# A change to a kernel

A Trainium2 kernel in Tile. Each change is traced through the code before it is run; then its result is given, and at the end why.

## The inputs

From the reference program:

~~~python
D_MODEL = 1024
BATCH = 1
SEQ = 256
DEPTH = 1
CHUNK = 64
N_META = 16
Q_BLOCK = 128
HEAD_DIM = 64
N_HEADS_FOX = 8
N_HEADS_SB = 8
WIDTH_FOX = N_HEADS_FOX * HEAD_DIM
WIDTH_SB = N_HEADS_SB * HEAD_DIM
D_FF = 2816
CONV_WIDTH = 3
EPS = 1e-6
SPLIT_SIZES = (WIDTH_FOX, WIDTH_FOX, WIDTH_FOX, N_HEADS_FOX,
               WIDTH_SB, WIDTH_SB, WIDTH_SB, D_MODEL, D_MODEL)
PROJ_WIDTH = sum(SPLIT_SIZES)
SPLIT_POINTS = tuple(sum(SPLIT_SIZES[:i + 1]) for i in range(len(SPLIT_SIZES) - 1))
PLE_DIM = 256
N_DIFF_HEADS = 8
DIFF_HEAD_DIM = 64
DIFF_V_DIM = 2 * DIFF_HEAD_DIM
N_RET_HEADS = 4
RET_KEY_DIM = 128
RET_VAL_DIM = 2 * RET_KEY_DIM
D_FF_2 = 4 * D_MODEL
RET_CHUNK = 128
DIFF_QK_W = N_DIFF_HEADS * 2 * DIFF_HEAD_DIM
DIFF_V_W = N_DIFF_HEADS * DIFF_V_DIM
RET_QK_W = N_RET_HEADS * RET_KEY_DIM
RET_V_W = N_RET_HEADS * RET_VAL_DIM
D_IN = sum(IN_SPLITS)
_drawn_inputs = setup_inputs
def setup_inputs(seed=0):
    out = dict(first_inputs(seed))
    for name, value in second_inputs(seed + 1).items():
        if name != "x":
            out[name + "_2"] = value
    return out
def setup_inputs(seed=0):
    import zlib
    import numpy as np
    out = dict(_drawn_inputs(seed))
    spreads = {}
    factors = {'conv_b': 3.039,
     'g_mix_2': 5.298,
     'lam_q1_2': 200.0,
     'lam_k1_2': 5.993,
     'lam_q2_2': 40.84,
     'lam_k2_2': 23.877,
     'g_diff_sub_2': 190.3,
     'g_ret_sub_2': 37.996,
     'g_mlp_2': 13.837,
     'g_ple_2': 200.0,
     'w_ple_gate_2': 31.568,
     'p_2': 8.0,
     'w_ple_2': 8.0}
    for name, (base, spread) in spreads.items():
        noise = np.random.default_rng([zlib.crc32(name.encode()), seed]).standard_normal(out[name].shape)
        drawn = base * np.exp(spread * noise) if base else spread * noise
        out[name] = __import__('jax').numpy.asarray(drawn.astype(out[name].dtype))
    for name, factor in factors.items():
        out[name] = (out[name] * factor).astype(out[name].dtype)
    return out
~~~

## The kernel

This version passes the check below. Parts that the changes do not touch are left out, as marked.

~~~python
from contextlib import ExitStack
import numpy as np
import concourse.bass as bass
import concourse.bass_isa as bass_isa
import concourse.tile as tile
from concourse import mybir
from concourse._compat import with_exitstack
F32 = mybir.dt.float32
F32R = mybir.dt.float32r
BF16 = mybir.dt.bfloat16
AF = mybir.ActivationFunctionType
ALU = mybir.AluOpType
AX = mybir.AxisListType
PSUM = bass.MemoryType.PSUM
P = 128
D = 1024
KD = D // P
L1 = 272
T0 = 14
NQ = L1 - T0
N2 = 256
FF1 = 2816
# ... lines 23 to 25 left out
EPS = 1e-6
NEG = -1.0e30
BIG = 2.0 ** 120
LAM_INIT = 0.2
SLAB = 8 * 264
SIGMOID = "sigmoid_and_others"
EXP_LN = "natural_log_exp_and_others"
AHEAD = 2
RAW = 5
WARM = 10
TOK1 = ((0, 128), (128, 128), (256, 16))
TOKQ = ((0, 86), (86, 86), (172, 86))
TOK2 = ((0, 128), (128, 128))
def f32(ap):
    return ap.bitcast(F32)
class Weights:
    def __init__(self, nc, raw, hi, lo, plan):
        self.nc, self.rawp, self.hip, self.lop = nc, raw, hi, lo
        self.plan = plan
        self.raw, self.parts = {}, {}
        self.loaded = 0
        self.units = 0
        self.todo = []
        self.at = 0
        self.share = self.lows = 0
    def load(self, upto):
        while self.loaded < min(upto, 2 * len(self.plan)):
            i, half = divmod(self.loaded, 2)
            src, nk, ncol = self.plan[i]
            k0, k1 = (nk // 2, nk) if half else (0, nk // 2)
            t = self.rawp.tile([P, SLAB // 2], F32, tag="raw", name="raw")
            v = t[:, :(k1 - k0) * ncol].rearrange("p (k c) -> p k c", k=k1 - k0)
            self.nc.sync.dma_start(v, src[k0 * P:k1 * P, :].rearrange("(k p) c -> p k c", p=P))
            self.raw[self.loaded] = t
            self.loaded += 1
    def split_unit(self):
# ... lines 62 to 64 left out
        _, nk, ncol = self.plan[i]
        if half == 0:
            self.parts[i] = (self.hip.tile([P, SLAB], F32R, tag="whi", name="whi"),
                             self.lop.tile([P, SLAB], F32R, tag="wlo", name="wlo"))
        hi, lo = self.parts[i]
# ... lines 70 to 76 left out
    def finish(self):
        for lo, w, hi in self.todo:
            self.lows += 1
            eng = self.nc.gpsimd if self.share and self.lows % self.share == 0 else self.nc.vector
            eng.tensor_tensor(lo, w, f32(hi), ALU.subtract)
        self.todo = []
        self.load(self.units + RAW)
    def start(self, n=None):
        lead = self.units - 2 * self.at
        for _ in range(min(2 * AHEAD - lead, n or (2 if lead < 2 else 1))):
            self.split_unit()
    def pump(self, n=None):
        self.start(n)
        self.finish()
    def next(self):
        i = self.at
        while self.units < 2 * (i + 1):
            self.split_unit()
            self.finish()
        self.at = i + 1
        _, nk, ncol = self.plan[i]
        hi, lo = self.parts.pop(i)
        return (hi[:, :nk * ncol].rearrange("p (k c) -> p k c", k=nk),
                lo[:, :nk * ncol].rearrange("p (k c) -> p k c", k=nk))
class Side:
    def __init__(self):
        self.evacs, self.first = [], []
        self.active, self.queue = [], []
        self.clock = 0
        self.due = 0
    def add(self, gen, gap=2.0):
        self.queue.append((gen, gap))
    @staticmethod
    def step(gens):
        keep = []
        for g in gens:
            try:
                next(g)
                keep.append(g)
            except StopIteration:
                pass
        return keep
    def evac(self):
        self.first = self.step(self.first)
        keep = []
        for stage, g in sorted(self.evacs, key=lambda e: e[0]):
            if self.step([g]):
                keep.append((stage + 1, g))
        self.evacs = keep
    def tick(self):
        self.clock += 1
        self.active = self.step(self.active)
        if self.queue and self.clock >= self.due:
            g, gap = self.queue.pop(0)
            self.due = max(self.due + gap, self.clock + gap - 0.75)
            self.active += self.step([g])
    def flush(self):
        while self.evacs:
            self.evac()
    def drain(self):
        while self.queue or self.active:
            self.tick()
# ... lines 139 to 143 left out
):
    nc = tc.nc
    ctx.enter_context(tc.manual_schedule())
    cp = ctx.enter_context(tc.tile_pool(name="const", bufs=1))
    up = ctx.enter_context(tc.tile_pool(name="act", bufs=1))
    rawp = ctx.enter_context(tc.tile_pool(name="rawp", bufs=RAW))
    hip = ctx.enter_context(tc.tile_pool(name="hip", bufs=3))
    lop = ctx.enter_context(tc.tile_pool(name="lop", bufs=3))
    tp = ctx.enter_context(tc.tile_pool(name="tmp", bufs=2))
    sp = ctx.enter_context(tc.tile_pool(name="small", bufs=2))
    mmp = ctx.enter_context(tc.tile_pool(name="mm", bufs=4, space=PSUM))
    atp = ctx.enter_context(tc.tile_pool(name="at", bufs=4, space=PSUM))
    V, A, T, G = nc.vector, nc.scalar, nc.tensor, nc.gpsimd
    w_in, w_in_2 = w_in[0], w_in_2[0]
    plan = []
    def cols(w, c0, n, k0=0, nk=KD):
        plan.append((w[k0 * P:(k0 + nk) * P, c0:c0 + n], nk, n))
    def all_cols(w, c0, width, step=256, nk=KD):
        for c in range(c0, c0 + width, step):
            cols(w, c, step, 0, nk)
# ... lines 164 to 196 left out
    side = Side()
    def unit(tag, dtype=F32, shape=(P, KD, N2)):
        return up.tile(list(shape), dtype, tag=tag, name=tag)
    tab = cp.tile([P, 256], F32, name="tab")
    ident, ntri = tab[:, 0:128], tab[:, 128:256]
    misc = unit("ple", shape=(P, 2048))
    grow = misc[:, 0:512].rearrange("p (a c) -> p a c", a=4)
    gc = cp.tile([P, 256], F32, name="gc")
# ... lines 205 to 229 left out
    dist = cp.tile([P, 384], F32, name="dist")
    G.dma_start(dist, table[:, 1092:1476])
    bf = cp.tile([8, 1], F32, name="bf")
    G.dma_start(bf, b_forget.rearrange("a h -> h a"))
    lamv = cp.tile([1, 4, 64], F32, name="lamv")
    for i, ap in enumerate((lam_q1, lam_q2, lam_k1, lam_k2)):
        G.dma_start(lamv[:, i, :], ap)
    ones = cp.tile([P, P], F32, name="ones")
    nones = cp.tile([P, P], F32, name="nones")
    ss0 = cp.tile([P, 3], F32, name="ss0")
    epsc = cp.tile([P, 1], F32, name="epsc")
    ccol = cp.tile([P, 3, 8], F32, name="ccol")
    identb = cp.tile([P, P], BF16, name="identb")
    maskb = cp.tile([P, 2, 418], BF16, name="maskb")
# ... lines 244 to 250 left out
    def bank(pool, tag):
        return pool.tile([P, 512], F32, tag=tag, name=tag)
    def at():
        return bank(atp, "at")
    def mm():
        return bank(mmp, "mm")
    def mul(o, a, b):
        V.tensor_tensor(o, a, b, ALU.mult)
    def add(o, a, b):
        V.tensor_tensor(o, a, b, ALU.add)
    def stt(o, a, s, b, op0=ALU.mult, op1=ALU.mult):
        V.scalar_tensor_tensor(out=o, in0=a, scalar=s, in1=b, op0=op0, op1=op1)
    def split(hi, lo, src):
        A.activation(hi, src, AF.Copy)
        V.tensor_tensor(lo, src, f32(hi), ALU.subtract)
    def split_gain(hi, lo, src, g):
        A.activation(hi, src, AF.Identity, scale=g)
        stt(lo, src, g, f32(hi), ALU.mult, ALU.subtract)
    def mm3(ps, sh, sl, mh, ml, first, last, part=None):
        if part != 1:
            T.matmul(ps, sh, mh, start=first, stop=False)
            T.matmul(ps, sl, mh, start=False, stop=False)
        if part != 0:
            T.matmul(ps, sh, ml, start=False, stop=last)
    def feat_tile(ps, W, c, m, X, k, kx, s0, n, first, last, part=None):
        mm3(ps[:m, :n], W[0][:, k, c:c + m], W[1][:, k, c:c + m],
            X[0](kx)[:, s0:s0 + n], X[1](kx)[:, s0:s0 + n], first, last, part)
    def chunks(hi, lo):
        return (lambda k: hi[:, k, :]), (lambda k: lo[:, k, :])
    def rstd_narrow(ss, rows, c, invn, cap=False):
        y0 = sp.tile([P, 16], F32, tag="ny", name="ny")[:rows, :c]
        t = sp.tile([P, 16], F32, tag="nt", name="nt")[:rows, :c]
        y = sp.tile([P, 16], F32, tag="nr", name="nr")[:rows, :c]
        hv = sp.tile([P, 16], F32, tag="nh", name="nh")[:rows, :c]
        if cap:
            v = sp.tile([P, 16], F32, tag="nv", name="nv")[:rows, :c]
            keep = sp.tile([P, 16], F32, tag="nk", name="nk")[:rows, :c]
            V.tensor_scalar(out=keep, in0=ss, scalar1=BIG, scalar2=None, op0=ALU.is_lt)
            V.tensor_scalar(out=v, in0=ss, scalar1=BIG, scalar2=invn, op0=ALU.min, op1=ALU.mult)
            V.tensor_scalar(out=v, in0=v, scalar1=EPS, scalar2=None, op0=ALU.add)
            low = sp.tile([P, 16], F32, tag="nl", name="nl")[:rows, :c]
            V.tensor_scalar(out=low, in0=v, scalar1=2.0 ** 60, scalar2=None, op0=ALU.is_le)
            stt(keep, low, 2.0 ** -32, keep, ALU.max, ALU.mult)
            stt(v, low, 2.0 ** -64, v, ALU.max, ALU.mult)
            A.activation(y0, v, AF.Ln)
            V.tensor_scalar(out=hv, in0=v, scalar1=-0.5, scalar2=None, op0=ALU.mult)
        else:
            A.activation(y0, ss, AF.Ln, bias=epsc[:rows, 0:1], scale=invn)
            V.tensor_scalar(out=hv, in0=ss, scalar1=-0.5 * invn, scalar2=-0.5 * EPS, op0=ALU.mult,
                            op1=ALU.add)
        A.activation(y0, y0, AF.Exp, scale=-0.5)
        if c <= 3:
            for i in range(c):
                stt(t[:, i:i + 1], y0[:, i:i + 1], y0[:, i:i + 1], hv[:, i:i + 1])
        else:
            mul(t, y0, y0)
            mul(t, t, hv)
        stt(y, t, 1.5, y0, ALU.add, ALU.mult)
        if cap:
            mul(y, y, keep)
        return y
    class Sums:
        def __init__(self, toks, count=KD, new=None, acc=False, early=False):
            self.toks, self.left, self.ps, self.new = toks, count, None, new or at
            self.acc, self.early, self.held = acc, early, None
        def tile(self, n):
            if self.acc and self.held is None:
                self.held = tp_tile("acc", n)
                return self.held
            return tp_tile("sq", n)
        def columns(self, sq):
            first = self.ps is None
            if first:
                self.ps = self.new()
            for i, (t0, n) in enumerate(self.toks):
                T.matmul(self.ps[:n, i:i + 1], sq[:, t0:t0 + n], ones[:, 0:1],
                         start=first and i == 0, stop=self.left == 0, skip_group_check=True)
        def add(self, sq):
            self.left -= 1
            if self.acc and self.left:
                if sq is not self.held:
                    add(self.held, self.held, sq)
                if self.left == 1 and self.early:
                    self.columns(self.held)
                return
            if self.acc and not self.early:
                self.columns(self.held)
            self.columns(sq)
        def rstd(self, invn=1.0 / D):
            rows = max(n for _, n in self.toks)
            n = len(self.toks)
            return rstd_narrow(self.ps[:rows, :n], rows, n, invn)
    def bcast(ps, y, toks):
        for i, (t0, n) in enumerate(toks):
            T.matmul(ps[:, t0:t0 + n], y[0:n, i:i + 1].to_broadcast([n, P]), ident[0:n, 0:n],
                     start=True, stop=True)
    def tp_tile(tag, n):
        if tag == "acc":
            return tp.tile([P, NQ], F32, tag="acc", name="acc", bufs=2)[:, :n]
        if n <= L1:
            return tp.tile([P, L1], F32, tag="s", name=tag, bufs=8)[:, :n]
        return tp.tile([P, 418], F32, tag="b", name=tag, bufs=7)[:, :n]
    def period(gen=None, finish=True):
        ws.start()
        side.evac()
        if gen is not None:
            side.evacs.append((0, gen))
        side.tick()
        if finish:
            ws.finish()
    def feat_tiles(slabs, X, s0, n):
        for _ in range(slabs):
            W = ws.next()
            for c in range(0, W[0].shape[2] - W[0].shape[2] % P, P):
                yield lambda ps, k, nk, part=None, W=W, c=c: feat_tile(
                    ps, W, c, P, X, k, k, s0, n, k == 0, k == nk - 1, part)
    def token_tiles(slabs, X):
        for _ in range(slabs):
            W = ws.next()
            for t in range(2):
                yield lambda ps, k, nk, W=W, ts=slice(t * P, (t + 1) * P): mm3(
                    ps[:, 0:256], X[0](k)[:, ts], X[1](k)[:, ts], W[0][:, k, :], W[1][:, k, :],
                    k == 0, k == nk - 1)
    def linear(tiles, nk, evac, wave=0, make=None, sums=None, after=None, settle=9, hold=0):
        j = 0
        if wave:
            for _ in range(settle):
                if side.evacs:
                    side.evac()
            got = [next(tiles) for _ in range(wave)]
            pss = [mm() for _ in got]
            sqs = []
            for k in range(nk):
                if make is not None:
                    sqs.append(make(k))
                for part in ((0, 1) if make is not None else (None,)):
                    for ps, f in zip(pss, got):
                        f(ps, k, nk, part)
                if sums is not None and k:
                    sums.add(sqs[k - 1])
                if k == nk - 2:
                    side.flush()
            if sums is not None:
                sums.add(sqs[nk - 1])
            if after is not None:
                side.first = side.step([after])
            for ps in pss:
                side.evacs.append((0, evac(ps, j)))
                side.tick()
                if after is None:
                    ws.pump()
                j += 1
        for f in tiles:
            ps = mm()
            for k in range(nk):
                f(ps, k, nk)
                if k == 4 and side.first:
                    side.first = side.step(side.first)
            period(evac(ps, j), j + 1 != hold)
            j += 1
    def deep(groups, kall, X, n, evac, hold=False):
        side.flush()
        for g in range(groups):
            pss = [mm(), mm()]
            for k0 in range(0, kall, 8):
                W = ws.next()
                nk = min(8, kall - k0)
                for t in range(2):
                    for k in range(nk):
                        feat_tile(pss[t], W, t * P, P, X, k, k0 + k, 0, n,
                                  k0 + k == 0, k0 + k == kall - 1)
                    last = k0 + nk == kall
                    period(evac(pss[t], 2 * g + t) if last else None,
                           not hold or not last or 2 * g + t + 1 < 2 * groups)
    R = cp.tile([P, KD, NQ], F32, name="R")
    xh = unit("xh", F32R, (P, KD, L1))
    xl = unit("xl", F32R, (P, KD, L1))
    X1 = chunks(xh, xl)
    zb = cp.tile([P, 512], BF16, name="zb")
    V.memset(zb, 0.0)
    ps = mm()
    for _ in range(WARM):
        T.matmul(ps, zb[:, 0:P], zb, start=True, stop=True)
# ... lines 434 to 438 left out
    gps = at()
    T.transpose(gps[:, 0:32], grow[0:32, 0, :], ident[0:32, 0:32])
    A.activation(gc[:, 0:32], gps[:, 0:32], AF.Copy)
    def head_transpose(k):
        ps = at()
        ks = slice(k * P, (k + 1) * P)
        T.transpose(ps[:, 0:128], htok[:, 0, ks], ident)
        T.transpose(ps[:, 128:256], htok[:, 1, ks], ident)
        T.transpose(ps[:, 256:272], htok2[0:16, ks], ident[0:16, 0:16])
        return ps
    heads = {}
    junk = unit("u3", shape=(P, 2, D))
    def sumsq(o, src, acc):
        V.tensor_tensor_reduce(out=o, in0=src, in1=src, op0=ALU.mult, op1=ALU.add, scale=1.0,
                               scalar=0.0, accum_out=acc)
    sumsq(junk[0:16, 1], htok2[0:16, :], ss0[0:16, 2:3])
    def head_high(k):
        A.activation(xh[:, k, :], heads[k][:, 0:L1], AF.Identity, scale=gc[:, k:k + 1])
# ... lines 457 to 474 left out
    rb = up.tile([P, L1], F32, tag="rbA", name="rb")
    rb8 = up.tile([P, NQ], F32, tag="rbB", name="rb8")
    def first_stats():
        y = rstd_narrow(ss0, P, 3, 1.0 / D)
        yield
        ps = at()
        bcast(ps, y, TOK1)
        A.activation(rb, ps[:, :L1], AF.Copy)
        A.activation(rb8, ps[:, T0:L1], AF.Copy, scale=0.125)
    def set_up():
        A.activation(maskb.rearrange("p a c -> p (a c)"), mask32, AF.Copy)
        A.activation(identb, ident, AF.Copy)
        ps = at()
        T.transpose(ps[:, 32:73], grow[0:41, 1, :], ident[0:41, 0:41])
        T.transpose(ps[:, 73:161], grow[0:88, 2, :], ident[0:88, 0:88])
        T.transpose(ps[:, 161:249], grow[0:88, 3, :], ident[0:88, 0:88])
        A.activation(gc[:, 32:249], ps[:, 32:249], AF.Copy)
        V.tensor_scalar(out=gc[:, 40:41], in0=gc[:, 40:41], scalar1=1.0 - LAM_INIT, scalar2=None,
                        op0=ALU.mult)
        yield
    nlam = cp.tile([P, 1], F32, name="nlam")
    def lam_task():
        t = sp.tile([1, 2, 64], F32, tag="lt", name="lt")
        s = sp.tile([1, 4], F32, tag="ls", name="ls")
        mul(t, lamv[:, 0:2, :], lamv[:, 2:4, :])
        V.tensor_reduce(out=s[:, 0:2], in_=t, axis=AX.X, op=ALU.add)
        A.activation(s[:, 0:2], s[:, 0:2], AF.Exp)
        V.tensor_tensor(s[:, 2:3], s[:, 1:2], s[:, 0:1], ALU.subtract)
        V.tensor_scalar(out=s[:, 3:4], in0=s[:, 2:3], scalar1=-LAM_INIT, scalar2=None, op0=ALU.add)
        yield
        ps = at()
        T.matmul(ps[:, 0:1], ones[0:1, :], s[0:1, 3:4], start=True, stop=True)
        V.tensor_copy(nlam, ps[:, 0:1])
    G_MIX, G_DIFF, G_RET, G_MLP, G_PLE, G_FIN = 32, 40, 41, 49, 57, 65
    CW, CB = (73, 117, 161), 205
    def g1(i):
        return gc[:, i:i + 1]
    u4 = unit("u4", shape=(P, KD, L1))
# ... lines 513 to 539 left out
        V.tensor_scalar(out=nx, in0=nx, scalar1=-1.0, scalar2=bf, op0=ALU.mult, op1=ALU.subtract)
        A.activation(t, nx, AF.Abs)
        A.activation(t, t, AF.Exp, scale=-1.0)
        A.activation(t, t, AF.Ln, bias=1.0)
        yield
        stt(nx, nx, 0.0, t, ALU.max, ALU.add)
        V.tensor_tensor_scan(out=t, data0=nx, data1=nx, initial=0.0, op0=ALU.add, op1=ALU.bypass)
# ... lines 547 to 553 left out
    def ev_k(k):
        def go(ps, c):
            mul(k[:, c, :], ps[:, :L1], rb)
            yield
        return go
    def ev_q(q, task, gap):
        def go(ps, c):
            mul(q[:, c, :], ps[:, :NQ], rb8)
            side.add(task(2 * c), gap)
            side.add(task(2 * c + 1), gap)
            yield
        return go
    def scores(S, m, k, q, c, r):
        T.matmul(S[:, 0:418], identb, maskb[:, m, :], start=True, stop=False, skip_group_check=True)
        k, q = k[r:r + 64, c, :], q[r:r + 64, c, :]
        T.matmul(S[:, 0:258], k[:, 0:128], q, start=False, stop=False, skip_group_check=True)
        T.matmul(S[:, 258:402], k[:, 128:256], q[:, 114:258], start=False, stop=False,
                 skip_group_check=True)
        T.matmul(S[0:16, 402:418], k[:, 256:272], q[:, 242:258], start=False, stop=True,
                 skip_group_check=True)
    pair = {}
    def fox(h):
        c, r = h // 2, 64 * (h % 2)
        S = at()
# ... lines 578 to 580 left out
        V.tensor_scalar(out=m, in0=S[:, 0:258], scalar1=ccol[:, 0, h:h + 1], scalar2=None, op0=ALU.add)
# ... lines 582 to 593 left out
        ps = at()
# ... lines 595 to 612 left out
    def sbk(h):
        c, r = h // 2, 64 * (h % 2)
        S = at()
# ... lines 616 to 619 left out
        A.activation(a, a, AF.Exp, scale=-1.0)
        A.activation(a, a, AF.Ln, bias=1.0)
# ... lines 622 to 632 left out
        ps = pair["s"]
# ... lines 634 to 643 left out
    def va_phase():
        W = None
        for i in range(2):
            units = ws.units
            W = W2 = None
            if i == 0:
# ... lines 650 to 652 left out
                for k in range(KD):
                    head_make(k)
                    if k == 0:
                        W = ws.next()
# ... lines 657 to 663 left out
                for c in range(2):
                    side.evacs.append((0, ev_v(pss[c], c, True)))
            else:
                W = ws.next()
                for c in range(2):
                    ps = mm()
                    for k in range(KD):
                        feat_tile(ps, W, c * P, P, X1, k, k, 0, L1, k == 0, k == KD - 1)
                    period(ev_v(ps, 2 + c, True))
        ps = mm()
        for k in range(KD):
            feat_tile(ps, W, 256, 8, X1, k, k, 0, L1, k == 0, k == KD - 1)
        period(ev_f(ps))
    def at_offset(evac, j0):
        return lambda ps, j: evac(ps, j + j0)
    va_phase()
    Oh = unit("u2", F32R, (P, KD, NQ))
    Ol = unit("u3", F32R, (P, KD, NQ))
    for i in (0, 2):
        linear(feat_tiles(1, X1, 0, L1), KD, at_offset(ev_k(ka), i))
        linear(feat_tiles(1, X1, T0, NQ), KD, at_offset(ev_q(qa, fox, 2.0), i))
    linear(feat_tiles(2, X1, 0, L1), KD, ev_k(kb))
    linear(feat_tiles(2, X1, T0, NQ), KD, ev_q(qb, sbk, 1.5))
    linear(feat_tiles(2, X1, 0, L1), KD, lambda ps, c: ev_v(ps, c, False))
    ga = unit("u0", shape=(P, KD, NQ))
    gb = unit("u1", shape=(P, KD, NQ))
    def ev_gate(ps, j):
        mul((ga if j < 8 else gb)[:, j % 8, :], ps[:, :NQ], rbq)
        yield
    linear(feat_tiles(8, X1, T0, NQ), KD, ev_gate)
    side.flush()
    side.drain()
    A.activation(ga, ga, AF.Sigmoid)
    A.activation(gb, gb, AF.Sigmoid)
    A.preload_act_table_set(EXP_LN)
    def ev_fox(ps, j):
        mul(ga[:, j, :], ps[:, :NQ], ga[:, j, :])
        yield
    xh = unit("xh", F32R, (P, KD, L1))
    xl = unit("xl", F32R, (P, KD, L1))
    X1 = chunks(xh, xl)
    def ev_mix(ps, j):
        t = tp_tile("t", NQ)
        mul(t, ps[:, :NQ], gb[:, j, :])
        add(t, t, ga[:, j, :])
        A.activation(xh[:, j, 0:NQ], t, AF.Copy)
        yield
        V.tensor_tensor(xl[:, j, 0:NQ], t, f32(xh[:, j, 0:NQ]), ALU.subtract)
    OB = (lambda k: Oh[:, 4 + k, :]), (lambda k: Ol[:, 4 + k, :])
    linear(feat_tiles(2, chunks(Oh, Ol), 0, NQ), 4, ev_fox)
    linear(feat_tiles(2, OB, 0, NQ), 4, ev_mix)
    ptok = unit("u4", shape=(P, 2, 256))
    G.dma_start(ptok, p_2[0, 0].rearrange("(t p) c -> p t c", p=P))
    pwr = unit("u0", shape=(P, 2, D))
    G.dma_start(pwr, w_ple[0].rearrange("(k p) c -> p k c", p=P))
    pwh, pwl = unit("u1", F32R, (P, 2, 768)), unit("u2", F32R, (P, 2, 768))
    pw = unit("u6", F32R, (P, 8, N2))
    ph, pl = pw[:, 0:2, :], pw[:, 2:4, :]
    raw = unit("u7", shape=(P, KD, NQ))
    def ev_raw(n, sums):
        def go(ps, j):
            sq = sums.tile(n)
            A.activation(sq, ps[:, :n], AF.Square)
            A.activation(raw[:, j, 0:n], ps[:, :n], AF.Copy)
            yield
            sums.add(sq)
        return go
    def p_prep():
        for k in range(2):
            ps = at()
            for t in range(2):
                T.transpose(ps[:, t * P:(t + 1) * P], ptok[:, t, k * P:(k + 1) * P], ident)
            yield
            split(ph[:, k, :], pl[:, k, :], ps[:, 0:N2])
        yield
        for k in range(2):
            split(pwh[:, k, :], pwl[:, k, :], pwr[:, k, 0:768])
            yield
        split(pw[:, 4:6, :], pw[:, 6:8, :], pwr[:, :, 768:1024])
    side.add(p_prep())
    sm = Sums(TOKQ, acc=True, early=True)
    linear(feat_tiles(4, X1, 0, NQ), KD, ev_raw(NQ, sm), wave=3, hold=KD)
    side.drain()
    ple = unit("ple")
    def residual(sums, toks, off, n, gout, gnext, fill):
        side.evac()
        fill(0)
        side.flush()
        y = sums.rstd()
        ws.finish()
        fill(1)
        pb = at()
        bcast(pb, y, toks)
        fill(2)
        hi = unit("xh", F32R, (P, KD, L1))
        lo = unit("xl", F32R, (P, KD, L1))
        sqs = {}
        def res(k):
            return R[:, k, off:off + n]
        def normed(k, eng):
            t = tp_tile("t", n)
            stt(t, raw[:, k, 0:n], g1(gout + k), pb[:, :n])
            eng.tensor_tensor(res(k), res(k), t, ALU.add)
        def high(k):
            A.activation(hi[:, k, 0:n], res(k), AF.Identity, scale=g1(gnext + k))
            sqs[k] = tp_tile("sq", n)
            A.activation(sqs[k], res(k), AF.Square)
        def make(k):
            if k == 0:
                normed(0, V)
                normed(1, G)
                high(0)
            if k + 2 < KD:
                normed(k + 2, G)
            if k + 1 < KD:
                high(k + 1)
            stt(lo[:, k, 0:n], res(k), g1(gnext + k), f32(hi[:, k, 0:n]), ALU.mult, ALU.subtract)
            if k in (2, 4):
                ws.start(1)
            if k in (3, 5):
                ws.finish()
            if k in (0, 1, 5, 6):
                fill(3)
            return sqs[k]
        return chunks(hi, lo), make
    def next_rstd(sums, n, dst, box, table=None):
        y = box["y"] = sums.rstd()
        if table is not None:
            A.preload_act_table_set(table)
        yield
        ps = at()
        bcast(ps, y, sums.toks)
        for d, s in dst:
            A.activation(d, ps[:, :n], AF.Copy, scale=s)
    def ple_filler(W, j0, pairs):
        X = chunks(ph, pl)
        todo = list(range(j0, j0 + 2 * sum(pairs), 2))
        held = []
        def fill(stage):
            if stage == 3:
                if held:
                    j, ps = held.pop(0)
                    A.activation(ple[:, j:j + 2, :].rearrange("p a c -> p (a c)"), ps, AF.Copy)
                return
            for _ in range(pairs[stage]):
                j = todo.pop(0)
                ps = at() if len(held) < 2 else mm()
                for i in range(2):
                    for k in range(2):
                        feat_tile(ps[:, i * N2:(i + 1) * N2], W, (j - j0 + i) * P, P, X, k, k, 0, N2,
                                  k == 0, k == 1)
                held.append((j, ps))
        return fill
    box = {}
    X2, make = residual(sm, TOKQ, 0, NQ, 8, 16, ple_filler((pwh, pwl), 0, (1, 1, 1)))
    fh = [unit(f"u{i}", F32R) for i in range(3)]
    fl = [unit(f"u{i + 3}", F32R) for i in range(3)]
    rb2 = up.tile([P, NQ], F32, tag="rbC", name="rb2")
    conv = {}
    def ev_conv(ps, j):
        g, i = divmod(j, 2)
        val = g % 2
        f = 2 * (g // 2) + i
        ch = f + KF1 * val
        ur = tp_tile("ur", NQ)
        mul(ur, ps[:, :NQ], rb2)
        t = tp.tile([P, 418], F32, tag="b", name="cv", bufs=7)[:, :N2]
        A.activation(t, ur[:, 2:258], AF.Identity, bias=g1(CB + ch), scale=g1(CW[2] + ch))
        yield
        stt(t, ur[:, 1:257], g1(CW[1] + ch), t, ALU.mult, ALU.add)
        stt(t, ur[:, 0:256], g1(CW[0] + ch), t, ALU.mult, ALU.add)
        if not val:
            A.activation(t, t, AF.Gelu_apprx_tanh)
            conv[f] = t
            return
        yield
        mul(t, t, conv.pop(f))
        A.activation(fh[f // 8][:, f % 8, :], t, AF.Copy)
        yield
        V.tensor_tensor(fl[f // 8][:, f % 8, :], t, f32(fh[f // 8][:, f % 8, :]), ALU.subtract)
    s1 = Sums(TOKQ)
    ws.share = 4
    linear(feat_tiles(KF1, X2, 0, NQ), KD, ev_conv, wave=3, make=make, sums=s1,
           after=next_rstd(s1, NQ, [(rb2, 1.0)], box))
    ws.share = 0
    raw = unit("u7", shape=(P, KD, NQ))
    sf = Sums(TOK2, acc=True, early=True)
    deep(4, KF1, (lambda k: fh[k // 8][:, k % 8, :], lambda k: fl[k // 8][:, k % 8, :]), N2,
         ev_raw(N2, sf), hold=True)
    A.preload_act_table_set(EXP_LN)
    X3, make = residual(sf, TOK2, 2, N2, 24, G_MIX, ple_filler(
        (pw[:, 4:6, :], pw[:, 6:8, :]), 6, (0, 1, 0)))
    Rx = R[:, :, 2:258]
    rb3 = up.tile([P, N2], F32, tag="rbA", name="rb3")
    rbn = up.tile([P, N2], F32, tag="rbB", name="rbn")
    rbk = up.tile([P, N2], F32, tag="rbC", name="rbk")
    q2 = unit("u0")
    k2 = unit("u1")
    va = unit("u2", shape=(P, 2, D))
    u3 = unit("u3")
    qr, kr = u3[:, 0:4, :], u3[:, 4:8, :]
    vr = unit("u4", shape=(P, 2, D))
    yr = unit("u7")
    ya = None
    def ev_to(dst, scale, j0=0, task=None):
        def go(ps, j):
            mul(dst[:, j0 + j, :], ps[:, :N2], scale)
            if task is not None:
                side.add(task(j0 + j), 3.0)
            yield
        return go
    def ev_tokens(dst):
        def go(ps, j):
            c, t = divmod(j, 2)
            A.activation(dst[:, t, c * 256:(c + 1) * 256], ps[:, 0:256], AF.Identity,
                         scale=r3[:, t:t + 1])
            yield
        return go
    ssd = cp.tile([P, 16], F32, name="ssd")
    ssr = cp.tile([P, 8], F32, name="ssr")
    def diff(h):
        al = tp_tile("al", 384)
        A.activation(al, dist, AF.Copy, scale=float(2.0 ** -(h + 1)))
        S = [at(), at()]
        for c in range(2):
# ... lines 889 to 893 left out
        st = sp.tile([P, 8], F32, tag="st", name="st")
        for c in range(2):
            for t, (a, b) in enumerate(((0, 128), (128, 384))):
                i = 2 * c + t
                V.tensor_tensor_reduce(out=nl[c][:, a:b], in0=S[c][:, a:b], in1=al[:, a:b],
                                       op0=ALU.add, op1=ALU.min, scale=1.0, scalar=3.0e38,
                                       accum_out=st[:, i:i + 1])
                A.activation(nl[c][:, a:b], nl[c][:, a:b], AF.Exp, bias=st[:, i:i + 1], scale=-1.0,
                             accum_out=st[:, 4 + i:5 + i])
        yield
        rs = sp.tile([P, 4], F32, tag="rs", name="rs")
        V.reciprocal(rs, st[:, 4:8])
        V.tensor_scalar(out=rs[:, 2:4], in0=rs[:, 2:4], scalar1=nlam, scalar2=None, op0=ALU.mult)
        for t, (a, b) in enumerate(((0, 128), (128, 384))):
            V.tensor_scalar(out=nl[1][:, a:b], in0=nl[1][:, a:b], scalar1=rs[:, 2 + t:3 + t],
                            scalar2=None, op0=ALU.mult)
            stt(nl[0][:, a:b], nl[0][:, a:b], rs[:, t:t + 1], nl[1][:, a:b], ALU.mult, ALU.add)
        pt = at()
        for i in range(3):
            T.transpose(pt[:, i * P:(i + 1) * P], nl[0][:, i * P:(i + 1) * P], ident)
        yield
        aT = tp_tile("aT", 384)
        A.activation(aT, pt[:, 0:384], AF.Copy)
        ps = at()
        hs = slice(h * P, (h + 1) * P)
        T.matmul(ps[:, 0:256], va[:, 0, hs], aT[:, 0:256], start=True, stop=False,
                 skip_group_check=True)
        T.matmul(ps[:, 128:256], va[:, 1, hs], aT[:, 256:384], start=False, stop=True,
                 skip_group_check=True)
        yield
        A.activation(ya[:, h, :], ps[:, 0:256], AF.Copy)
        sq = tp_tile("sq", N2)
        V.tensor_scalar(out=sq, in0=ps[:, 0:256], scalar1=-2.0 ** 64, scalar2=2.0 ** 64, op0=ALU.max,
                        op1=ALU.min)
        A.activation(sq, sq, AF.Square, scale=2.0 ** -4)
        s = Sums(TOK2, 1)
        s.add(sq)
        yield
        V.tensor_copy(ssd[:, 2 * h:2 * h + 2], s.ps[:, 0:2])
    def diff_norm():
        y = rstd_narrow(ssd, P, 16, 2.0, cap=True)
        yield
        for h in range(8):
            ps = at()
            bcast(ps, y[:, 2 * h:2 * h + 2], TOK2)
            yield
            t = tp_tile("t", N2)
            stt(t, ya[:, h, :], g1(G_DIFF), ps[:, 0:N2])
            split(yah[:, h, :], yal[:, h, :], t)
    def ret_norm():
        for _ in range(3):
# ... lines 945 to 964 left out
    def ret(h):
        dec = tp_tile("dec", 384)
        G.dma_start(dec, table[:, 1476 + 384 * h:1860 + 384 * h])
        S = at()
# ... lines 969 to 971 left out
        s = tp_tile("e", 418)[:, :384]
        mul(s, S[:, 0:384], dec)
        yield
        ps = at()
        for e in range(2):
            vs = slice(h * 256 + e * P, h * 256 + (e + 1) * P)
            o = e * 256
            T.matmul(ps[:, o:o + 256], vr[:, 0, vs], s[:, 0:256], start=True, stop=False,
# ... lines 980 to 982 left out
        yield
        A.activation(yr[:, 2 * h:2 * h + 2, :].rearrange("p a c -> p (a c)"), ps, AF.Copy)
        sq = [tp_tile("sq", N2), tp_tile("sq", N2)]
        A.activation(sq[0], ps[:, 0:256], AF.Square)
        A.activation(sq[1], ps[:, 256:512], AF.Square)
        s = Sums(TOK2, 2)
        s.add(sq[0])
        s.add(sq[1])
        yield
        V.tensor_copy(ssr[:, 2 * h:2 * h + 2], s.ps[:, 0:2])
    sx = Sums(TOK2)
    def ev_qk(ps, j):
        return ev_to(q2 if j < 2 else k2, rbn if j < 2 else rb3)(ps, j % 2)
    linear(feat_tiles(2, X3, 0, N2), KD, ev_qk, wave=3, make=make, sums=sx,
           after=next_rstd(sx, N2, [(rbn, -0.125), (rb3, 1.0), (rbk, 128.0 ** -0.5)], box))
    r3 = cp.tile([P, 2], F32, name="r3")
    V.tensor_copy(r3, box["y"])
    linear(token_tiles(4, X3), KD, ev_tokens(va))
    side.flush()
    ya = unit("u5")
    side.add(diff(0), 3.0)
    side.add(diff(1), 3.0)
    for j in (2, 4, 6):
        linear(feat_tiles(1, X3, 0, N2), KD, ev_to(q2, rbn, j))
        linear(feat_tiles(1, X3, 0, N2), KD, ev_to(k2, rb3, j, diff))
    linear(feat_tiles(2, X3, 0, N2), KD, ev_to(qr, rb3))
    linear(feat_tiles(2, X3, 0, N2), KD, ev_to(kr, rbk))
    linear(token_tiles(4, X3), KD, ev_tokens(vr))
    side.flush()
    for h in range(4):
        side.add(ret(h))
    gr = unit("u6")
    linear(feat_tiles(4, X3, 0, N2), KD, ev_to(gr, rb3))
    yah = unit("u0", F32R)
    yal = unit("u1", F32R)
    gate_a = unit("u2")
    side.add(diff_norm(), 1.0)
    yrh = unit("u3", F32R)
    linear(feat_tiles(4, X3, 0, N2), KD, ev_to(gate_a, rb3))
    side.flush()
    side.drain()
    yrl = unit("u5", F32R)
    side.add(ret_norm(), 1.0)
    gate_r = unit("u4")
    linear(feat_tiles(4, X3, 0, N2), KD, ev_to(gate_r, rb3))
    side.flush()
    def ev_brd(ps, j):
        mul(gate_a[:, j, :], ps[:, :N2], gate_a[:, j, :])
        yield
    linear(feat_tiles(4, chunks(yah, yal), 0, N2), KD, ev_brd)
    side.drain()
    A.activation(gate_r, gate_r, AF.Sigmoid)
    A.preload_act_table_set(EXP_LN)
    mh = unit("xh", F32R, (P, KD, L1))
    ml = unit("xl", F32R, (P, KD, L1))
    def ev_brr(ps, j):
        t = tp_tile("t", NQ)[:, :N2]
        mul(t, ps[:, :N2], gate_r[:, j, :])
        add(t, t, gate_a[:, j, :])
        A.activation(mh[:, j, 0:N2], t, AF.Copy)
        yield
        V.tensor_tensor(ml[:, j, 0:N2], t, f32(mh[:, j, 0:N2]), ALU.subtract)
    linear(feat_tiles(4, chunks(yrh, yrl), 0, N2), KD, ev_brr)
    side.flush()
    xh = unit("u3", F32R)
    xl = unit("u5", F32R)
    def ev_x(hi, lo, scale, gain, sums):
        def go(ps, j):
            r = Rx[:, j, :]
            if scale is None:
                add(r, ps[:, :N2], r)
            else:
                t = tp_tile("t", N2)
                mul(t, ps[:, :N2], scale)
                add(r, r, t)
            A.activation(hi[:, j, :], r, AF.Identity, scale=g1(gain + j))
            sq = sums.tile(N2)
            A.activation(sq, r, AF.Square)
            yield
            stt(lo[:, j, :], r, g1(gain + j), f32(hi[:, j, :]), ALU.mult, ALU.subtract)
            sums.add(sq)
        return go
    s2 = Sums(TOK2, acc=True)
    linear(feat_tiles(4, chunks(mh, ml), 0, N2), KD, ev_x(xh, xl, None, G_MLP, s2), wave=3)
    gh = [unit(f"u{i}", F32R) for i in (0, 1, 2, 4)]
    gl = [unit(f"u{i}", F32R) for i in (6, 7)]
    rbs = up.tile([P, N2], F32, tag="rbA", name="rbs")
    def ev_ff1(ps, j):
        t = tp_tile("t", NQ)[:, :N2]
        A.activation(t, ps[:, :N2], AF.Relu)
        hi, lo = gh[j // 8][:, j % 8, :], gl[j // 8][:, j % 8, :]
        mul(t, t, t)
        A.activation(hi, t, AF.Copy)
        yield
        V.tensor_tensor(lo, t, f32(hi), ALU.subtract)
    side.evac()
    gl += [unit(t, F32R, (P, KD, L1))[:, :, 0:N2] for t in ("xh", "xl")]
    linear(feat_tiles(16, chunks(xh, xl), 0, N2), KD, ev_ff1, wave=3, settle=0)
    side.flush()
    def square_rb():
        yield from next_rstd(s2, N2, [(rbs, 1.0)], box)
        mul(rbs, rbs, rbs)
    side.add(square_rb())
    xh2 = unit("u3", F32R)
    xl2 = unit("u5", F32R)
    s3 = Sums(TOK2, acc=True)
    deep(4, KF2, (lambda k: gh[k // 8][:, k % 8, :], lambda k: gl[k // 8][:, k % 8, :]), N2,
         ev_x(xh2, xl2, rbs, G_PLE, s3))
    side.evac()
    rb5 = up.tile([P, N2], F32, tag="rbB", name="rb5")
    yo = unit("u0", shape=(P, 2, D))
    ob = []
    def ev_ple_gate(ps, j):
        t = tp_tile("t", NQ)[:, :N2]
        r = Rx[:, j, :]
        mul(t, ps[:, :N2], rb5)
        A.activation(t, t, AF.Sigmoid)
        yield
        mul(t, t, ple[:, j, :])
        add(r, r, t)
        A.activation(t, r, AF.Identity, scale=g1(G_FIN + j))
        sq = s4.tile(N2)
        A.activation(sq, r, AF.Square)
        if j == 7:
            A.preload_act_table_set(EXP_LN)
        yield
        s4.add(sq)
        if j % 4 == 0:
            ob.extend([at(), at()])
        for i in range(2):
            o = ob[2 * (j // 4) + i]
            T.transpose(o[:, (j % 4) * P:(j % 4 + 1) * P], t[:, i * P:(i + 1) * P], ident)
    s4 = Sums(TOK2, KD, mm, True)
    linear(feat_tiles(4, chunks(xh2, xl2), 0, N2), KD, ev_ple_gate, wave=3, settle=0,
           after=next_rstd(s3, N2, [(rb5, 1.0)], box, SIGMOID))
    side.flush()
    y = s4.rstd()
    for i in range(2):
        A.activation(yo[:, i, 0:512], ob[i], AF.Identity, scale=y[:, i:i + 1])
        V.tensor_scalar(out=yo[:, i, 512:1024], in0=ob[2 + i], scalar1=y[:, i:i + 1], scalar2=None,
                        op0=ALU.mult)
        nc.sync.dma_start(out[0, i * P:(i + 1) * P, :], yo[:, i, :])
def _table():
    p = np.arange(P, dtype=np.float64)[:, None]
    t = np.zeros((P, 3012), np.float64)
    t[:, 0:128] = np.eye(P)
    t[:, 128:256] = -(p >= np.arange(P)[None, :]).astype(np.float64)
    q = np.concatenate([np.arange(T0, L1), np.arange(128, L1), np.arange(256, L1)])[None, :]
    s = p + np.concatenate([np.zeros(258), np.full(144, 128.0), np.full(16, 256.0)])[None, :]
    t[:, 256:674] = np.where((s <= q) & (s < L1), 0.0, NEG)
    t[:, 674:1092] = np.where((s < q) & (s < L1), 0.0, NEG)
    d = np.concatenate([p - np.arange(128)[None, :], p + 128 - np.arange(256)[None, :]], axis=1)
    t[:, 1092:1476] = np.where(d >= 0, d, -NEG)
    for h in range(4):
        lg = np.log(1.0 - 2.0 ** (-5.0 - h))
        r = np.concatenate([np.arange(256)[None, :] - p, np.arange(128)[None, :] - p], axis=1)
        t[:, 1476 + 384 * h:1860 + 384 * h] = np.where(r >= 0, np.exp(lg * np.maximum(r, 0)), 0.0)
    return t.astype(np.float32)
_INS = ['x', 'meta_tokens', 'norm_gains', 'w_in', 'b_forget', 'w_o_fox', 'w_o_sb', 'w_out', 'w_up',
        'conv_w', 'conv_b', 'w_down', 'p_2', 'g_mix_2', 'w_in_2', 'lam_q1_2', 'lam_k1_2', 'lam_q2_2',
        'lam_k2_2', 'g_diff_sub_2', 'g_ret_sub_2', 'w_branch_diff_2', 'w_branch_ret_2', 'w_out_2',
        'g_mlp_2', 'w_ff1_2', 'w_ff2_2', 'g_ple_2', 'w_ple_gate_2', 'w_ple_2', 'g_final_2', 'table']
_OUTS = [((1, 256, 1024), 'float32')]
def kernel(**inputs):
# ... lines 1147 to 1153 left out
    for name in _INS:
        a = np.ascontiguousarray(inputs[name])
        arrays[f"in_{name}_dram"] = a
        args.append(nc.dram_tensor(f"in_{name}_dram", a.shape, _mybir.dt.from_np(a.dtype), kind="ExternalInput").ap())
    for i, (shape, dtype) in enumerate(_OUTS):
        dt = _mybir.dt.from_np(np.dtype(dtype))
        args.append(nc.dram_tensor(f"out_{i}_dram", shape, dt, kind="ExternalOutput").ap())
# ... lines 1161 to 1165 left out
~~~

## The check

Each version is built for the chip and then run in the instruction-level simulator with its race detector on. The run must end, and the outputs must be finite and agree with the reference within bounds. A version can fail by a data race, a semaphore race, a deadlock, NaN or inf, wrong values, a read of memory that it has not written, or a refusal by the build. The simulator fills memory that was never written with NaN and refuses most reads of bytes that still belong to an earlier tile. Tile gives a tile its slot at its first write; tiles of one tag take their slots in the order in which the code first writes them, while other ready work may be reordered; a deadlock over slots is found when the kernel is built.

## Change 1, to the kernel above

~~~diff
--- before.py
+++ after.py
@@ -368,9 +368,9 @@
         for _ in range(slabs):
             W = ws.next()
             for t in range(2):
-                yield lambda ps, k, nk, W=W, ts=slice(t * P, (t + 1) * P): mm3(
+                yield lambda ps, k, nk, part=None, W=W, ts=slice(t * P, (t + 1) * P): mm3(
                     ps[:, 0:256], X[0](k)[:, ts], X[1](k)[:, ts], W[0][:, k, :], W[1][:, k, :],
-                    k == 0, k == nk - 1)
+                    k == 0, k == nk - 1, part)
     def linear(tiles, nk, evac, wave=0, make=None, sums=None, after=None, settle=9, hold=0):
         j = 0
         if wave:
@@ -744,7 +744,7 @@
     sm = Sums(TOKQ, acc=True, early=True)
     linear(feat_tiles(4, X1, 0, NQ), KD, ev_raw(NQ, sm), wave=3, hold=KD)
     side.drain()
-    ple = unit("ple")
+    ple = unit("ple", shape=(P, 2, D))
     def residual(sums, toks, off, n, gout, gnext, fill):
         side.evac()
         fill(0)
@@ -795,27 +795,29 @@
         bcast(ps, y, sums.toks)
         for d, s in dst:
             A.activation(d, ps[:, :n], AF.Copy, scale=s)
-    def ple_filler(W, j0, pairs):
-        X = chunks(ph, pl)
-        todo = list(range(j0, j0 + 2 * sum(pairs), 2))
+    def ple_filler(W, w0, stages):
         held = []
         def fill(stage):
             if stage == 3:
                 if held:
-                    j, ps = held.pop(0)
-                    A.activation(ple[:, j:j + 2, :].rearrange("p a c -> p (a c)"), ps, AF.Copy)
+                    dst, src = held.pop(0)
+                    A.activation(dst, src, AF.Copy)
                 return
-            for _ in range(pairs[stage]):
-                j = todo.pop(0)
+            for toks, c0, n in stages[stage]:
                 ps = at() if len(held) < 2 else mm()
-                for i in range(2):
+                for i, t in enumerate(toks):
+                    ts = slice(t * P, (t + 1) * P)
                     for k in range(2):
-                        feat_tile(ps[:, i * N2:(i + 1) * N2], W, (j - j0 + i) * P, P, X, k, k, 0, N2,
-                                  k == 0, k == 1)
-                held.append((j, ps))
+                        mm3(ps[:, i * n:(i + 1) * n], ph[:, k, ts], pl[:, k, ts],
+                            W[0][:, k, c0 - w0:c0 - w0 + n], W[1][:, k, c0 - w0:c0 - w0 + n],
+                            k == 0, k == 1)
+                m = len(toks)
+                held.append((ple[:, toks[0]:toks[0] + m, c0:c0 + n],
+                             ps[:, 0:m * n].rearrange("p (a c) -> p a c", a=m)))
         return fill
     box = {}
-    X2, make = residual(sm, TOKQ, 0, NQ, 8, 16, ple_filler((pwh, pwl), 0, (1, 1, 1)))
+    X2, make = residual(sm, TOKQ, 0, NQ, 8, 16, ple_filler(
+        (pwh, pwl), 0, ([((0, 1), 512, 256)], [((0,), 0, 512)], [((1,), 0, 512)])))
     fh = [unit(f"u{i}", F32R) for i in range(3)]
     fl = [unit(f"u{i + 3}", F32R) for i in range(3)]
     rb2 = up.tile([P, NQ], F32, tag="rbC", name="rb2")
@@ -852,7 +854,7 @@
          ev_raw(N2, sf), hold=True)
     A.preload_act_table_set(EXP_LN)
     X3, make = residual(sf, TOK2, 2, N2, 24, G_MIX, ple_filler(
-        (pw[:, 4:6, :], pw[:, 6:8, :]), 6, (0, 1, 0)))
+        (pw[:, 4:6, :], pw[:, 6:8, :]), 768, ([], [((0, 1), 768, 256)], [])))
     Rx = R[:, :, 2:258]
     rb3 = up.tile([P, N2], F32, tag="rbA", name="rb3")
     rbn = up.tile([P, N2], F32, tag="rbB", name="rbn")
@@ -1046,7 +1048,7 @@
     side.flush()
     xh = unit("u3", F32R)
     xl = unit("u5", F32R)
-    def ev_x(hi, lo, scale, gain, sums):
+    def ev_x(hi, lo, scale, gain, sums, turn=None):
         def go(ps, j):
             r = Rx[:, j, :]
             if scale is None:
@@ -1060,6 +1062,8 @@
             A.activation(sq, r, AF.Square)
             yield
             stt(lo[:, j, :], r, g1(gain + j), f32(hi[:, j, :]), ALU.mult, ALU.subtract)
+            if turn is not None:
+                turn(j, r)
             sums.add(sq)
         return go
     s2 = Sums(TOK2, acc=True)
@@ -1085,43 +1089,50 @@
     side.add(square_rb())
     xh2 = unit("u3", F32R)
     xl2 = unit("u5", F32R)
-    s3 = Sums(TOK2, acc=True)
+    ob = []
+    def turn(j, r):
+        if j == 0:
+            ob.extend([at() for _ in range(4)])
+        for t in range(2):
+            T.transpose(ob[2 * t + j // 4][:, (j % 4) * P:(j % 4 + 1) * P], r[:, t * P:(t + 1) * P],
+                        ident)
+    s3 = Sums(TOK2, KD, mm, True)
     deep(4, KF2, (lambda k: gh[k // 8][:, k % 8, :], lambda k: gl[k // 8][:, k % 8, :]), N2,
-         ev_x(xh2, xl2, rbs, G_PLE, s3))
-    side.evac()
-    rb5 = up.tile([P, N2], F32, tag="rbB", name="rb5")
-    yo = unit("u0", shape=(P, 2, D))
-    ob = []
+         ev_x(xh2, xl2, rbs, G_PLE, s3, turn))
+    gfin = unit("u0", shape=(P, D))
+    G.dma_start(gfin, g_final[None, :].to_broadcast([P, D]))
+    yo = unit("u1", shape=(P, 2, D))
+    ssp = cp.tile([P, 8], F32, name="ssp")
+    ny = cp.tile([P, 2], F32, name="ny")
+    def gate_rstd():
+        y = s3.rstd()
+        V.tensor_scalar(out=ny, in0=y, scalar1=-1.0, scalar2=None, op0=ALU.mult)
+        yield
     def ev_ple_gate(ps, j):
-        t = tp_tile("t", NQ)[:, :N2]
-        r = Rx[:, j, :]
-        mul(t, ps[:, :N2], rb5)
-        A.activation(t, t, AF.Sigmoid)
-        yield
-        mul(t, t, ple[:, j, :])
-        add(r, r, t)
-        A.activation(t, r, AF.Identity, scale=g1(G_FIN + j))
-        sq = s4.tile(N2)
-        A.activation(sq, r, AF.Square)
-        if j == 7:
-            A.preload_act_table_set(EXP_LN)
-        yield
-        s4.add(sq)
-        if j % 4 == 0:
-            ob.extend([at(), at()])
-        for i in range(2):
-            o = ob[2 * (j // 4) + i]
-            T.transpose(o[:, (j % 4) * P:(j % 4 + 1) * P], t[:, i * P:(i + 1) * P], ident)
-    s4 = Sums(TOK2, KD, mm, True)
-    linear(feat_tiles(4, chunks(xh2, xl2), 0, N2), KD, ev_ple_gate, wave=3, settle=0,
-           after=next_rstd(s3, N2, [(rb5, 1.0)], box, SIGMOID))
+        c, t = divmod(j, 2)
+        cs = slice(c * 256, (c + 1) * 256)
+        g = tp_tile("t", N2)
+        A.activation(g, ps[:, :N2], AF.Exp, scale=ny[:, t:t + 1])
+        V.tensor_scalar(out=g, in0=g, scalar1=BIG, scalar2=1.0, op0=ALU.min, op1=ALU.add)
+        V.reciprocal(g, g)
+        mul(g, g, ple[:, t, cs])
+        add(g, ob[2 * t + c // 2][:, (c % 2) * 256:(c % 2 + 1) * 256], g)
+        sq = tp_tile("sq", N2)
+        A.activation(sq, g, AF.Square, accum_out=ssp[:, 4 * t + c:4 * t + c + 1])
+        mul(yo[:, t, cs], g, gfin[:, cs])
+        if c == 3:
+            ss = sp.tile([P, 1], F32, tag="sf", name="sf")
+            V.tensor_reduce(out=ss, in_=ssp[:, 4 * t:4 * t + 4], axis=AX.X, op=ALU.add)
+            y = rstd_narrow(ss, P, 1, 1.0 / D)
+            rows = slice(t * P, (t + 1) * P)
+            A.activation(yo[:, t, 0:512], yo[:, t, 0:512], AF.Copy, scale=y)
+            nc.sync.dma_start(out[0, rows, 0:512], yo[:, t, 0:512])
+            V.tensor_scalar(out=yo[:, t, 512:1024], in0=yo[:, t, 512:1024], scalar1=y, scalar2=None,
+                            op0=ALU.mult)
+            A.dma_start(out[0, rows, 512:1024], yo[:, t, 512:1024])
+        yield
+    linear(token_tiles(4, chunks(xh2, xl2)), KD, ev_ple_gate, wave=3, settle=0, after=gate_rstd())
     side.flush()
-    y = s4.rstd()
-    for i in range(2):
-        A.activation(yo[:, i, 0:512], ob[i], AF.Identity, scale=y[:, i:i + 1])
-        V.tensor_scalar(out=yo[:, i, 512:1024], in0=ob[2 + i], scalar1=y[:, i:i + 1], scalar2=None,
-                        op0=ALU.mult)
-        nc.sync.dma_start(out[0, i * P:(i + 1) * P, :], yo[:, i, :])
 def _table():
     p = np.arange(P, dtype=np.float64)[:, None]
     t = np.zeros((P, 3012), np.float64)
~~~

### Trace

1. Hunks in order.
 - `token_tiles`: lambda gains `part`.
 - `ple`: shape (P, KD, N2) becomes (P, 2, D), the same 2048 elements.
 - `ple_filler`: token-major products, `at`/`mm` banks; both call sites altered.
 - `ev_x`: optional `turn(j, r)` after the `lo` write.
 - Before the last `deep`: `ob` becomes four `at` banks, filled by transposes of R; `s3` moves to `mm`.
 - After `deep`: `side.evac()` and `rb5` go; `gfin` (u0), `yo` (u1), `ssp`, `ny`, `gate_rstd` come in.
 - `ev_ple_gate`: rewritten token-major, `Exp` and `reciprocal` in place of `Sigmoid`, stores inside; the old tail is removed.

2. `part`. `linear` in a wave calls `f(ps, k, nk, part)` with `part=None` when `make is None`. The old lambda took three positional arguments, and its fourth would have been `W`. The new signature puts `part` fourth, and `mm3` with `None` issues all three matmuls. Closed by `def mm3(..., part=None)`.

3. First filler. Stage 0: tokens (0,1), columns 512 to 767, two halves of 256 in one bank. Stages 1 and 2: one token block each, columns 0 to 511, one full bank of 512 fp32. Does the second half's `start` destroy the first? The Trainium skill's PSUM page says `first_mm` clears bits and not data over the bank, and the first half is finished by then. `W[0]` is `pwh`, width 768, so `c0 - w0 + n` is at most 768. `ph[:, k, ts]` spans 128 of 256 tokens. Every column of `ple[:, :, 0:768]` gets a write.

4. Second filler. `w0=768`, so the slice is 0:256 of `pw[:, 4:6, :]`. It fills `ple[:, 0:2, 768:1024]`. Held entries: three for the first filler and one for the second; `fill(3)` fires at k = 0, 1, 5, 6, four times, so all are popped. Closed by `if k in (0, 1, 5, 6)`.

5. Do four `at` banks for `ob` block anything? The pool has `bufs=4`. Earlier users: `s2.ps` is read by `s2.rstd()` in the first tick of `deep`, and the `square_rb` broadcast bank is read in the second. The first `turn` comes after the eighth period or so, when evac j=0 reaches its second step. First writes go `ob[0]`, `ob[2]` at j=0, then `ob[1]`, `ob[3]` at j=4. Nothing after `square_rb` calls `at()`: `s3` uses `mm` and `gate_rstd` allocates no bank. No cycle over `at`.

6. Transposes in `turn`: `ob[2t + j//4]`, columns `(j%4)*128`, from `r[:, t*128:(t+1)*128]`. `r` is the updated residual, written in the first step of the same generator. For j=7, t=1: `ob[3]`, columns 384:512. Later `ob[2*t + c//2][:, (c%2)*256:...]` with c=3 reads columns 256:512 of the bank for features 512 to 1023. The indexing matches.

7. The removed `side.evac()`: which evacuations does it leave unrun? `deep` ends with g=3, k0=24.
 - t=0: `period(evac(pss[0], 6))` calls `side.evac()`, then appends generator 6 unstarted.
 - t=1: `period(evac(pss[1], 7))` calls `side.evac()`, which steps generator 6 to its `yield`, so `hi[:, 6, :]` and `sq` are written. Generator 7 is then appended unstarted.
 So at the end of `deep`, `xh2[:, 6]` is written and `xl2[:, 6]` is not; for index 7 neither is. The old `side.evac()` here ran generator 6's second half, whose first line is `stt(lo[:, j, :], ...)`, and generator 7's first half.

8. Does anything between `deep` and the k=6 matmuls make up for it? The new lines are a DMA into `gfin`, tile calls and function definitions. `linear(..., wave=3, settle=0)` runs `for _ in range(settle)` zero times. `next(tiles)` calls `ws.next()`, whose printed lines do not touch `side`. In the k loop `make` and `sums` are None. The only call is `if k == nk - 2: side.flush()`, with nk=8: k=6, and it stands after the `for ps, f in zip(pss, got)` loop of the same trip.

9. By hand: k=0 reads `xh2[:, 0]` and `xl2[:, 0]`, long written. k=5: generator 5's first step ran in an earlier group's following periods and its second step well before the end of `deep` (appended in group 2), so it is written. k=6: `mm3` issues `T.matmul(ps, sl, mh, ...)` with `sl = xl2[:, 6, ts]`. The writer of those bytes, generator 6's `stt`, is emitted only in the flush that follows. Three tiles of the wave do this read.

10. What do those bytes hold? `xl2 = unit("u5", F32R)` is a fresh tile of tag u5, whose slot belonged to `xl` (the w_out output) and other tiles before. Slices 0 to 5 have been written under the new tile and slice 6 has not. Dependencies follow program order, so the later `stt` becomes a write after this read; no wait makes the matmul hold for it. The read therefore meets bytes that still belong to the earlier tile. Index 7 is safe, since the flush runs both steps of generator 7 before k=7.

11. Could a deadlock at build come first? `mm` order: group 3's two banks, then the wave's three, then `s3.ps`. The wave's third bank takes the slot of bank 6, whose readers (generator 6's first step) are already emitted. `s3.ps` takes bank 7's slot after generator 7's reads, emitted earlier in the same flush. The k=6 read has no producer to wait for, so it adds no cycle.

12. Gate and tail. `gate_rstd` runs after the k loop, when `s3.ps` is complete, and writes `ny` before the first `Exp`. `Exp` may overflow to inf for a strongly negative gate before `min` with `BIG` bounds it; this depends on values and comes later than k=6. `add(g, ob, g)` has one PSUM input, within the PSUM page's limit. `ssp` columns `4t+c` are all written by c=3. `A.activation(..., AF.Copy, scale=y)` uses a per-partition scale with `Copy`; the Trainium skill's ScalarE page gives scale as an immediate or pointer and lists no exception for Copy, so a builder refusal there stays a small open risk. `yo` is scaled in place, then stored by DMAs from SP and ACT, with waits left to the framework.

13. Weighing. The read of `xl2[:, 6]` before its write is certain from program order: the `side.evac()` that wrote it is gone, `settle=0` gives no substitute, and the flush comes one trip late. It precedes the possible overflow in `Exp`. The simulator refuses most reads of another tile's bytes, so the forecast is a failure of that kind; stale finite values or NaN would be lesser forms of the same fault.

Verdict before the run: it reads memory that it has not written, or goes out of bounds (chance of passing: 4 in 100).

### Result

The version read memory that it had not written, or went out of bounds.

~~~text
RuntimeError: Attempt to read data for sbuf tensor u5_9808 (id: 973) accessed memory that's potentially conflicting with
  - u5_8386 (line 199, id: 842)
~~~

## Trying a fix

Steps 7 to 10 found this. The refused tensor `u5_9808` is `xl2`; `u5_8386` is an earlier tile of tag u5, likely `xl`. The removed `side.evac()` set it off. A repair must run generator 6's `lo` write before the k=6 matmuls of the wave; restoring that line does so.

~~~diff
--- before.py
+++ after.py
@@ -1100,4 +1100,5 @@
     deep(4, KF2, (lambda k: gh[k // 8][:, k % 8, :], lambda k: gl[k // 8][:, k % 8, :]), N2,
          ev_x(xh2, xl2, rbs, G_PLE, s3, turn))
+    side.evac()
     gfin = unit("u0", shape=(P, D))
     G.dma_start(gfin, g_final[None, :].to_broadcast([P, D]))
~~~

Before the wave, generator 6 writes `xl2[:, 6]` and generator 7 writes `xh2[:, 7]`; the flush at k=6 writes `xl2[:, 7]` before k=7. `s3.ps` is still first written in that flush, after bank 7 has been read, so the `mm` count of four should hold. The old build passed, which removes the open question over `Copy` with a pointer scale. What remains is the unrun tail: an `Exp` overflow bounded by `BIG`, and the values of the token-major output. Chance of passing: 88 in 100.

The patched version produced NaN or inf.

~~~text
NonfiniteError: dt.float32@mm_10842_set:[[512, 128], [1, 256]]_acted has 16541 nonfinite elements, 50.4791259765625%
~~~

### A second try, on top of the first

The refusal of `u5_9808` is gone, so the first cause held; a second fault it hid now shows. The message names the activation result of an `mm` bank over 128 partitions and 256 columns: 16541 of 32768 elements are nonfinite. That fits `A.activation(g, ps[:, :N2], AF.Exp, scale=ny[:, t:t + 1])`, the overflow step 12 left open. The change replaced a bounded `Sigmoid` with `Exp` of the negated gate, which exceeds fp32 once its argument passes about 88.7. The inputs scale `w_ple_gate_2` by 31.568 and `g_ple_2` by 200, so about half the arguments, those of negative gates, lie beyond it. The `min` with `BIG` comes only after inf exists. A repair that keeps the exponential form must bound the argument before `Exp`; scaling and clamping at 80 in one VectorE instruction does.

~~~diff
--- before.py
+++ after.py
@@ -1114,5 +1114,7 @@
         cs = slice(c * 256, (c + 1) * 256)
         g = tp_tile("t", N2)
-        A.activation(g, ps[:, :N2], AF.Exp, scale=ny[:, t:t + 1])
+        V.tensor_scalar(out=g, in0=ps[:, :N2], scalar1=ny[:, t:t + 1], scalar2=80.0, op0=ALU.mult,
+                        op1=ALU.min)
+        A.activation(g, g, AF.Exp)
         V.tensor_scalar(out=g, in0=g, scalar1=BIG, scalar2=1.0, op0=ALU.min, op1=ALU.add)
         V.reciprocal(g, g)
~~~

The largest result is exp(80), about 5.5e34, below both fp32's limit and `BIG`; its reciprocal, about 1.8e-35, is still a normal number, and the true gate there is practically 0. Very negative arguments give 0 and a gate of 1. No tile or bank is added, and the one reader of `ps` moves to VectorE. The remaining risk is the rest of the tail, which may not have run yet: row sums, `gfin` scaling, stores and final values. Chance of passing: 86 in 100.

The patched version passed the check.

The runs confirm that the restored `side.evac()` removes the refused read and that clamping the argument removes the nonfinite result; the patched version was not run on a chip. Both faults are cured without any explicit wait added to the kernel. The multiplication by `ny` is no longer fused into `Exp`, gates below exp(-80) are held there, and the `min` with `BIG` is now idle. Without the clamp, the `min` would have turned an inf into `BIG` and the reciprocal would have been about 7.5e-37, so by the printed lines the final gate would have been practically 0 as well; what the clamp removes is the inf in the intermediate result, which the check refuses. "About half the arguments" is shown for the one reported bank only.

## Why change 1 failed

The rule that decides the first fault is the stated check: most reads of bytes that still belong to an earlier tile are refused, and this matmul's read of `xl2[:, 6]` is one of them. Before the change, `side.evac()` after `deep` protected these lines: it emitted the `lo` write of index 6 and the first half of index 7, and the flush after k=6 finished 7 before k=7.

The second rule is that NaN or inf fails a version. The second run shows it applied to an intermediate result, before `min` could bound it. The bounded `Sigmoid` had protected that place.

A chip would be harmed by the first fault too (not run): by program order the matmul precedes its producer, so it would use the old tile's low part as the correction for index 6.

The trace in hindsight. The forecast was right. Steps 7 to 10 decided it and hold. Step 11's bank order recounts: with four `mm` slots, the wave's third bank takes tile 6's slot and `s3.ps` takes tile 7's.

Both of step 12's doubts are answered. `AF.Copy` with a per-partition scale is accepted, since the patched version keeps that form and passes. The `Exp` overflow was real and came later than the k=6 read, as the step said; the later `min` with `BIG` did not spare the version from the check. Step 8 touched the partly left-out `split_unit` but said so by "printed lines".

To carry over. When a change removes a step call such as `side.evac()` between two phases of generator-driven evacuations, count which halves are still pending at the end of the first phase and compare each with the trip of the next phase that reads its output, including whether a flush stands before or after that read. When it replaces a bounded function with `Exp` and the argument can pass about 88.7, bound the argument before the call: bounding the result afterwards leaves an inf in between, which this check refuses.
